# A change to a kernel

A Trainium2 kernel in raw Bass. Each change is traced through the code before it is run; then its result is given, and at the end why.

## The inputs

From the reference program:

~~~python
D_MODEL = 1024
BATCH = 1
SEQ = 256
DEPTH = 1
GRID_W = 64
CTX_LEN = 256
N_MIXERS = 2
A_HEADS = 4
A_DK = 128
A_DV = 256
N_DIR = 2
CHUNK = 64
D_FF = 2816
EPS = 1e-6
A_PROJ = 2 * A_HEADS * A_DK + A_HEADS * A_DV + D_MODEL + 2 * N_DIR * A_HEADS
N_A = sum(1 for i in range(DEPTH) if i % N_MIXERS == 0)
N_B = DEPTH - N_A
DEPTH_2 = 2
N_A_LAYERS = DEPTH_2 // 2
N_B_LAYERS = DEPTH_2 - N_A_LAYERS
N_SUBLAYERS = 3
GLA_HEADS = 4
GLA_DK = D_MODEL // 2 // GLA_HEADS
GLA_DV = D_MODEL // GLA_HEADS
GLA_GATE_RANK = 16
GLA_TAU = 16.0
GLA_CHUNK = 64
MLA_HEADS = 8
QK_NOPE = 128
QK_ROPE = 64
V_HEAD = 128
KV_LORA = 256
Q_LORA = 384
ROPE_THETA = 10000.0
Q_BLOCK = 128
MAX_POS_OFFSET = 1024
_drawn_inputs = setup_inputs
def setup_inputs(seed=0):
    out = dict(first_inputs(seed))
    for name, value in second_inputs(seed + 1).items():
        if name != "x":
            out[name + "_2"] = value
    return out
def setup_inputs(seed=0):
    import zlib
    import numpy as np
    out = dict(_drawn_inputs(seed))
    spreads = {}
    factors = {'g_ffn': 3.145,
     'a_head_gain': 5.197,
     'f_b_conv': 8.0,
     'kv_cond_b_2': 8.0,
     'mla_g_q_2': 3.983}
    for name, (base, spread) in spreads.items():
        noise = np.random.default_rng([zlib.crc32(name.encode()), seed]).standard_normal(out[name].shape)
        drawn = base * np.exp(spread * noise) if base else spread * noise
        out[name] = __import__('jax').numpy.asarray(drawn.astype(out[name].dtype))
    for name, factor in factors.items():
        out[name] = (out[name] * factor).astype(out[name].dtype)
    return out
~~~

## The kernel

This version passes the check below. Parts that the changes do not touch are left out, as marked.

~~~python
import concourse.bass as bass
from concourse import mybir
from contextlib import ExitStack
import numpy as np
D, SEQ, FF = 1024, 256, 2816
P = 128
DT = D // P
FT = FF // P
HEADS, DK, DV, CHUNK = 4, 128, 256, 64
MLA_HEADS, ROPE, Q_LORA = 8, 64, 384
EPS = 1e-6
TILES = 16
# ... lines 13 to 49 left out
_names = [("ident", P), ("ones", P), ("sel", 8 * P), ("madd", 4 * SEQ), ("reset", SEQ),
# ... lines 51 to 56 left out
def build(nc, w_stream, m_stream, w_gup, xT, ctxT, c_cols, c_row, c2_row, cols_d, const_d,
          pos_d, out_d):
# ... lines 59 to 62 left out
    with ctx:
# ... lines 64 to 66 left out
        def sem(name):
            if name not in sems:
                sems[name] = ctx.enter_context(nc.semaphore(name))
            return sems[name]
# ... lines 71 to 75 left out
        X = sb("X", [P, 2, D])
# ... lines 77 to 123 left out
        OUT = at("OUT", 52, [P, DT, SEQ])
# ... lines 125 to 172 left out
        banks = ctx.enter_context(nc.psum_tensor("bank", [P, 8, 512], f32))
        bank = [banks[:, b] for b in range(8)]
# ... lines 175 to 181 left out
        ident, ones = cst("ident"), cst("ones")
# ... lines 183 to 216 left out
        def act_first_half(act, c):
# ... lines 218 to 223 left out
            nc.scalar.activation(w_hi(c, 0, HALF), raw[:, c % RAW_SLOTS, 0:HALF], ACT.Copy).then_inc(s_hih, 1)
        def act_second_half(act, c):
            act.wait_ge(s_raw[c % RAW_SLOTS], 16 * (c // RAW_SLOTS + 1))
            nc.scalar.activation(w_hi(c, HALF, CW), raw[:, c % RAW_SLOTS, HALF:], ACT.Copy).then_inc(s_hi, 1)
# ... lines 228 to 236 left out
        def act_split(act, c):
# ... lines 238 to 242 left out
            nc.scalar.activation(w_hi(c, 0, CW), raw[:, c % RAW_SLOTS], ACT.Copy).then_inc(s_hi, 1)
        def act_half_split(act, c, half):
# ... lines 245 to 249 left out
            ins = nc.scalar.activation(w_hi(c, a, b), raw[:, c % RAW_SLOTS, a:b], ACT.Copy)
# ... lines 251 to 259 left out
        def mm(out, lhsT, rhs, start):
            return nc.tensor.matmul(out, lhsT, rhs, start=start, stop=True, skip_group_check=True)
        def mm3(out, c, s, rhi, rlo, start):
            wh, wl = w_hi(c, s * P, (s + 1) * P), w_lo(c, s * P, (s + 1) * P)
            mm(out, wh, rhi, start)
            mm(out, wh, rlo, False)
            return mm(out, wl, rhi, False)
        def mm3w(out, c, w, hi, lo, start):
            wh, wl = w_hi(c, w, w + 512), w_lo(c, w, w + 512)
            mm(out, hi, wh, start)
            mm(out, hi, wl, False)
            return mm(out, lo, wh, False)
        def mm3p(out, c, k, hi, lo, start):
# ... lines 273 to 275 left out
            mm(out, hi, wh, start)
            mm(out, hi, wl, False)
            return mm(out, lo, wh, False)
        def mm_rounded(out, c, s, both, start):
            return mm(out, w_hi(c, s * P, (s + 1) * P), both.rearrange("p a n -> p (a n)"), start)
        def mm_rest(out, c, s, hi):
            return mm(out[:, 0:SEQ], w_lo(c, s * P, (s + 1) * P), hi, False)
# ... lines 283 to 295 left out
        def pe_first_chunks(pe, u0, c):
            def out(n, m):
                return bank[4 + n][:, m * SEQ:(m + 1) * SEQ]
            def high(k, n, m):
                w = w_hi(c + n, (m * DT + k) * P, (m * DT + k + 1) * P)
                mm(out(n, m), w, hhi[:, k], k == 0 and m == 0)
                mm(out(n, m), w, hlo[:, k], False)
            def low(k, n, m):
                return mm(out(n, m), w_lo(c + n, (m * DT + k) * P, (m * DT + k + 1) * P), hhi[:, k], False)
# ... lines 305 to 392 left out
        def act_squares(act, n, src, wait=None, table=True):
# ... lines 394 to 412 left out
        def pe_first_stat(pe):
            pe.wait_ge(s_pair, 1)
            for j in range(2):
                ins = mm(bank[7][:, 0:SEQ], ones, SQF[:, j], j == 0)
# ... lines 417 to 421 left out
        def pe_ctx_stat(pe):
            pe.wait_ge(s_pair, 2)
            for j in range(2):
                ins = mm(stat_bank(N_CTX), ones, SQF[:, j], j == 0)
# ... lines 426 to 428 left out
        def pe_stat(pe, n):
# ... lines 430 to 432 left out
            for j in range(NORMS[n]):
                pe.wait_ge(s_sq, before + j + 1)
                ins = mm(stat_bank(n), ones, sq(n)[:, j], j == 0)
# ... lines 436 to 461 left out
            MODULATED[_name] = _n
            _n += 8 if _name in ("x1", "ctx") else 4 if _name == "kv" else 11
        def dve_modulate(dve, n, A, sh, stage, src, hi=hhi, lo=hlo):
            u0 = U[stage]
            dve.wait_ge(s_rstd, n + 1)
            for j in range(DT + 1):
                if j < DT:
                    if u0 or j >= 3:
                        dve.wait_ge(s_h, u0 + max(j - 2, 0))
                    nc.vector.scalar_tensor_tensor(out=T[:, j % 3], in0=src[:, j], scalar=A(j), in1=rs(n),
                                                   op0=ALU.mult, op1=ALU.mult).then_inc(s_t, 1)
                if j:
                    k = j - 1
                    dve.wait_ge(s_hhi, u0 + k + 1)
                    nc.vector.scalar_tensor_tensor(out=lo[:, k], in0=T[:, k % 3], scalar=sh(k),
                                                   in1=hi[:, k].bitcast(f32), op0=ALU.add,
                                                   op1=ALU.subtract).then_inc(s_h, 1)
        def act_modulate(act, sh, stage, hi=hhi, between=lambda j: None):
            t0 = MODULATED[stage]
            for j in range(DT):
                act.wait_ge(s_t, t0 + j + 1)
                nc.scalar.activation(hi[:, j], T[:, j % 3], ACT.Identity, bias=sh(j)).then_inc(s_hhi, 1)
                between(j)
        U, _n = {}, 0
        for _name in ("x1", "ctx", "lstm_y", "f0", "f1", "gla", "gla_y", "f2", "f3", "kv", "mla", "mla_y", "f4"):
            U[_name] = _n
            _n += 4 if _name == "kv" else 8 if _name in ("x1", "ctx", "lstm_y", "gla_y", "mla_y") else 12
        PIECES = ((0, 2), (2, 4), (4, 6), (6, 8))
        def first_ready(name, k):
            return U[name] + k // 2 + 1
        def second_ready(name, k):
            return U[name] + len(PIECES) + k + 1
        s_rr, s_tw, s_xu = sem("row_rstd"), sem("row_product"), sem("x_rows_updated")
        s_ysq, s_xsq, s_uu = sem("out_rows_squared"), sem("x_half_squared"), sem("half_mean_square")
        s_xg, s_x2 = sem("x_rows_weighted"), sem("x_second_half_squared")
        s_crow, s_cgo = sem("gate_row_loaded"), sem("gate_coefs_ready")
        s_cgt, s_gfin = sem("gate_coefs_turned"), sem("final_gain_row_loaded")
        s_grc, s_gst = sem("gate_rows_copied"), sem("gate_row_stored")
        s_xn, s_tpn = sem("x_rows_normalised"), sem("normalised_transposed")
        POSTS = [s for s in STAGES if s not in PLAIN]
        PRES = [NEXT[s] for s in STAGES if NEXT[s]]
        PRE = {"f0": (24, 32, 2), "f1": (M_COND[0], M_COND[0] + 8, 3), "gla": (M_COND[0] + 24, M_COND[0] + 32, 4),
               "f2": (M_COND[0] + 48, M_COND[0] + 56, 5), "f3": (M_COND[1], M_COND[1] + 8, 6),
               "mla": (M_COND[1] + 24, M_COND[1] + 32, 7), "f4": (M_COND[1] + 48, M_COND[1] + 56, 8),
               "kv": (M_KV, M_KV + 8, 9)}
        XU, _n = {}, 0
        for _s in STAGES:
            XU[_s] = _n
            _n += 8 if _s == "f0" else 4
        OUT_LAST = {"lstm": C_LSTM + 16, "gla": C_GLA + 16, "mla": C_MLA_OUT + 3}
        for _f in range(5):
            OUT_LAST[f"f{_f}"] = C_FFN[_f] + FFN_CHUNKS - 1
        def rn(kind, stage, t):
            return ROW_NORMS.index((kind, stage, t))
        def xrow(t, h):
            return X[:, t, h * 512:(h + 1) * 512]
        KEPT = ("f3", "mla")
        def turned(pre, t, j):
            b, n = (j // 2, j % 2) if t else (((6, 7, 6, 7) if pre in KEPT else (6, 7, 5, 6))[j // 2],
                                              j // 4 * 2 + j % 2)
            return bank[b][:, n * P:(n + 1) * P]
        def bank_turned(t, j):
            return 8 * t + j // 2 * 2 + 2
        def turned_from(pre):
            return 16 * (PRES.index(pre) if pre else len(PRES))
        def pe_pre(pe, pre, t, halves=(0, 1)):
            for half in halves:
                pe.wait_ge(s_xn, 4 * PRES.index(pre) + 2 * t + half + 1)
                for j in range(4 * half, 4 * half + 4):
                    if t == 0 and j == (4 if pre in KEPT else 6):
                        pe.wait_ge(s_t, MODULATED[pre] + 1)
                    if t == 0 and j == 6 and pre in KEPT:
                        pe.wait_ge(s_vt, PRES.index(pre) + 1)
                    nc.tensor.transpose(turned(pre, t, j), XN[:, j * P:(j + 1) * P], ident).then_inc(s_tpn, 1)
        s_dg = sem("last_rstd_diagonal")
        def turned_out(t, j):
            return bank[(6, 4)[t] + j // 4][:, (j % 4) * P:(j % 4 + 1) * P]
        def pe_turn_out(pe, t):
            for j in range(DT):
                if t == 0 and j % 4 == 0:
                    pe.wait_ge(s_xu, XU["f4"] + j // 4 + 1)
                if t == 0:
                    nc.tensor.transpose(turned_out(t, j), X[:, t, j * P:(j + 1) * P], ident).then_inc(s_tpn, 1)
                else:
                    mm(turned_out(t, j), X[:, t, j * P:(j + 1) * P], ident, j % 4 == 0)
        def pe_add_out(pe):
            pe.wait_ge(s_dg, 1)
            for j in range(DT):
# ... lines 550 to 556 stand in the diff
            dve.wait_ge(s_xsq, OTHERS.index(n) + 1)
            nc.vector.tensor_scalar(uu[:, n:n + 1], ss[:, n, 0:1], 1.0 / D, EPS, ALU.mult, ALU.add).then_inc(s_uu, 1)
        def act_half(act, n):
            alink(act, nc.scalar.activation(uu[:, n:n + 1], ss[:, n, 0:1], ACT.Identity, bias=eps[:, 0:1],
                                            scale=1.0 / D))
        def act_row_rstd(act, n, src, wait, out=False, between=None):
            for h in range(2):
                act.wait_ge(*wait(h))
                ins = nc.scalar.activation(junk, src(h), ACT.Square, accum_out=ss[:, n, h:h + 1])
                if out:
                    ysq[0] += 1
                    ins.then_inc(s_ysq, 1)
                    act.wait_ge(s_ysq, ysq[0])
                    if h == 0:
                        act_half(act, n)
                elif h:
                    alink(act, ins)
                else:
                    ins.then_inc(s_xsq, 1)
                    act.wait_ge(s_xsq, OTHERS.index(n) + 1)
                if h == 0 and between is not None:
                    between()
            if not out:
                act.wait_ge(s_uu, OTHERS.index(n) + 1)
# ... lines 581 to 588 stand in the diff
            for h in range(2):
                act.wait_ge(s_xu, x0 + h + 1)
                ins = nc.scalar.activation(junk, xrow(t, h), ACT.Square, accum_out=ss[:, nf, h:h + 1])
                if h:
                    ins.then_inc(s_x2, 1)
                    act.wait_ge(s_x2, t + 1)
                else:
                    ins.then_inc(s_xsq, 1)
                    act.wait_ge(s_xsq, xs + 1)
                act.wait_ge(s_xg, 2 * t + h + 1)
                ins = nc.scalar.activation(junk, XN[:, h * 512:(h + 1) * 512], ACT.Square,
                                           accum_out=ss[:, np_, h:h + 1])
                if h:
                    alink(act, ins)
                else:
                    ins.then_inc(s_xsq, 1)
                    act.wait_ge(s_xsq, xs + 2)
            act.wait_ge(s_uu, xs + 2)
            alink(act, nc.scalar.activation(rl[:, np_:np_ + 1], ss[:, np_, 1:2], ACT.Ln, bias=uu[:, np_:np_ + 1],
                                            scale=1.0 / D))
            nc.scalar.activation(rr[:, np_:np_ + 1], rl[:, np_:np_ + 1], ACT.Exp, scale=-0.5).then_inc(s_rr, 1)
            alink(act, nc.scalar.activation(rl[:, nf:nf + 1], uu[:, nf:nf + 1], ACT.Ln))
            nc.scalar.activation(rr[:, nf:nf + 1], rl[:, nf:nf + 1], ACT.Exp, scale=-0.5).then_inc(s_rr, 1)
        def act_boundary(act, stage):
            pre = NEXT[stage]
            for t in range(2):
                if stage not in PLAIN:
                    act_row_rstd(act, rn("post", stage, t), lambda h: out_bank(t, h),
                                 lambda h: (s_tw, 4 * STAGES.index(stage) + 3) if t and h == 0
                                 else out_ready(stage, t, h), True,
                                 (lambda: act_half_split(act, DQ, 0) if pre == "mla" else None) if t == 0
                                 else (lambda: act_scaled(act, pre, 0, (0, 1))) if pre
                                 else lambda: act_turned_out(act, 0))
                    if t and pre == "mla":
                        act_half_split(act, DQ, 1)
                    if t and pre:
                        act_scaled(act, pre, 0, (4, 5))
                        act_scaled(act, pre, 0, (6, 7))
                x0 = XU[stage] + 2 * t
                if stage == "f0":
                    act_two_norms(act, t)
                elif pre:
                    act_row_rstd(act, rn("pre", pre, t), lambda h: xrow(t, h), lambda h: (s_xu, x0 + h + 1))
                if pre:
                    if t == 0 and stage in PLAIN:
                        act_scaled(act, pre, 0, (0, 1))
                        act_scaled(act, pre, 0, (4, 5))
                        act_scaled(act, pre, 0, (6, 7))
                elif t:
                    n = rn("post", "f4", 1)
                    act.wait_ge(s_rr, n + 1)
                    nc.scalar.activation(XN[:, 0:P], ident, ACT.Copy, scale=rr[:, n:n + 1]).then_inc(s_dg, 1)
                    act_turned_out(act, 1)
            if pre == "mla":
                act_squares(act, N_KVL, lambda j: halves(4)[j], lambda j: (s_pe, LATENT + 1), False)
            if pre:
                act_scaled(act, pre, 1, range(DT))
        def four(x):
            return x.rearrange("p (a b) -> p a b", a=4)
        def act_scaled(act, name, t, tiles):
            m0, _, q = PRE[name]
            p0 = turned_from("f3" if name == "kv" else name)
            act.wait_ge(s_h, U[name] + (2 if name == "kv" else len(PIECES)) * t)
            for j in tiles:
                act.wait_ge(s_tpn, p0 + bank_turned(t, j))
                ins = nc.scalar.activation(TX[:, j], turned("f3" if name == "kv" else name, t, j), ACT.Identity, bias=mod[:, m0 + j:m0 + j + 1],
                                           scale=coef[:, q, j:j + 1])
                if len(tiles) == DT or j == tiles[-1]:
                    ins.then_inc(s_t, 1)
        def dve_scaled(dve, name, tiles):
            m0, _, q = PRE[name]
            dve.wait_ge(s_tpn, turned_from(name) + bank_turned(0, tiles[-1]))
            for j in tiles:
# ... lines 662 to 674 left out
        def dve_pre(dve, pre, t):
# ... lines 676 to 678 left out
            if p or t:
                dve.wait_ge(s_tpn, 16 * p + 8 * t)
# ... lines 681 to 701 left out
                    nc.vector.tensor_tensor(tok(hlo, k, 1), TX[:, k], tok(hhi, k, 1).bitcast(f32),
                                            ALU.subtract).then_inc(s_h, 1)
        twc = [0]
        def dve_product(dve, stage, t, h):
            si = STAGES.index(stage)
            if t == 0 and h == 0:
                dve.wait_ge(s_crow, 16 * (si + 1))
            if stage in PLAIN or (t, h) == (1, 0):
                dve.wait_ge(*out_ready(stage, t, h))
            else:
                dve.wait_ge(s_ysq, 4 * POSTS.index(stage) + 2 * t + h + 1)
            if t:
                dve.wait_ge(s_xu, XU[stage] + h + 1)
            twc[0] += 1
            nc.vector.tensor_tensor(TW[:, h], out_bank(t, h), crow[:, h * 512:(h + 1) * 512],
                                    ALU.mult).then_inc(s_tw, 1)
        def dve_update(dve, stage, t, behind=lambda h: None):
            if stage == "f0":
                dve.wait_ge(s_gfin, 16)
                dve.wait_ge(s_tpn, 16 * PRES.index("f1") + 8 * t)
            for h in range(2):
                dve.wait_ge(s_tw, twc[0] - 1 + h)
                if stage in PLAIN:
                    nc.vector.tensor_tensor(xrow(t, h), xrow(t, h), TW[:, h], ALU.add).then_inc(s_xu, 1)
                    if stage == "f0":
                        dve.wait_ge(s_xu, XU[stage] + 2 * t + h + 1)
                        nc.vector.tensor_tensor(XN[:, h * 512:(h + 1) * 512], xrow(t, h),
                                                gfin[:, h * 512:(h + 1) * 512], ALU.mult).then_inc(s_xg, 1)
                else:
                    n = rn("post", stage, t)
                    dve.wait_ge(s_rr, n + 1)
                    nc.vector.scalar_tensor_tensor(out=xrow(t, h), in0=TW[:, h], scalar=rr[:, n:n + 1],
                                                   in1=xrow(t, h), op0=ALU.mult, op1=ALU.add).then_inc(s_xu, 1)
                behind(h)
            if stage == "f0":
                nf, np_ = rn("fin", stage, t), rn("pre", "f1", t)
                dve.wait_ge(s_xsq, OTHERS.index(nf) + 1)
                link(dve, nc.vector.tensor_scalar(uu[:, nf:nf + 1], ss[:, nf, 0:1], 1.0 / D, EPS, ALU.mult, ALU.add))
                dve.wait_ge(s_xsq, OTHERS.index(np_) + 1)
                link(dve, nc.vector.tensor_scalar(uu[:, np_:np_ + 1], ss[:, np_, 0:1], 1.0 / D, None, ALU.mult))
                dve.wait_ge(s_x2, t + 1)
                nc.vector.scalar_tensor_tensor(out=uu[:, nf:nf + 1], in0=ss[:, nf, 1:2], scalar=1.0 / D,
                                               in1=uu[:, nf:nf + 1], op0=ALU.mult, op1=ALU.add).then_inc(s_uu, 1)
                dve.wait_ge(s_uu, OTHERS.index(nf) + 1)
                nc.vector.scalar_tensor_tensor(out=uu[:, np_:np_ + 1], in0=uu[:, nf:nf + 1], scalar=EPS,
                                               in1=uu[:, np_:np_ + 1], op0=ALU.mult, op1=ALU.add).then_inc(s_uu, 1)
        def dve_final_rows(dve, t):
            n = rn("fin", "f0", t)
            dve.wait_ge(s_rr, rn("pre", "f1", t) + 1)
            for h in range(2):
                nc.vector.scalar_tensor_tensor(out=xrow(t, h), in0=xrow(t, h), scalar=rr[:, n:n + 1],
                                               in1=gfin[:, h * 512:(h + 1) * 512], op0=ALU.mult,
                                               op1=ALU.mult).then_inc(s_xu, 1)
        def dve_boundary(dve, stage):
            pre = NEXT[stage]
            for t in range(2):
                if t == 0:
                    dve_product(dve, stage, 0, 0)
                elif pre:
                    dve_scaled(dve, pre, (2, 3))
                if t and pre:
                    dve_first_piece(dve, pre, 0)
                    dve_first_piece(dve, pre, 1)
                dve_product(dve, stage, t, 1)
                if t and pre:
                    dve_update(dve, stage, t, lambda h: dve_first_piece(dve, pre, 2 + h))
                elif t == 0 or stage != "f4":
                    dve_update(dve, stage, t)
                if pre and stage != "f0":
                    dve_half(dve, rn("pre", pre, t))
                if t == 0:
                    dve_product(dve, stage, 1, 0)
                if pre:
                    dve_pre(dve, pre, t)
# ... lines 776 to 781 stand in the diff
                dve_second_tiles(dve, pre)
        def pe_gate_row(pe, stage, out):
            pe.wait_ge(s_cgo, STAGES.index(stage) + 1)
            nc.tensor.transpose(out, gcol[:].rearrange("p a b -> p (a b)"), ident).then_inc(s_cgt, 1)
        def act_gate_row(act, stage, turned_rows):
            si = STAGES.index(stage)
            act.wait_ge(s_cgt, si + 1)
            if si:
                act.wait_ge(s_gst, 16 * (si + (si > 1)))
            nc.scalar.activation(grow[:], turned_rows, ACT.Copy).then_inc(s_grc, 1)
        def pool_gate_store(pool, stage):
            si = STAGES.index(stage)
            pool.wait_ge(s_grc, si + 1)
            pool.dma_start(gate_d[si], grow[DT * si:DT * si + DT]).then_inc(s_gst, 16)
            if stage == "f0":
                pool.dma_start(gate_d[8], grow[DT * 8:DT * 9]).then_inc(s_gst, 16)
        def pool_gate_load(pool, stage):
            si = STAGES.index(stage)
            pool.wait_ge(s_gst, 16 * (si + 1 + (si > 0)))
            if si:
                pool.wait_ge(s_tw, 4 * si)
            else:
                pool.wait_ge(s_arg, 4 * HEADS)
            pool.dma_start(crow, gate_d[si].rearrange("a b -> (a b)").partition_broadcast(P)).then_inc(s_crow, 16)
            if stage == "f0":
                pool.dma_start(gfin[:], gate_d[8].rearrange("a b -> (a b)").partition_broadcast(P)).then_inc(s_gfin, 16)
        def dve_mod_unit(dve, u):
            dve.wait_ge(s_mod[unit_slot(u)], 16 * unit_loads(u))
            if u in (0, COND_UNITS):
                dve.wait_ge(s_cb, 2 if u else 1)
            a = FIRST_MODS + u
            nc.vector.scalar_tensor_tensor(out=unit_row(u), in0=unit_row(u), scalar=1.0,
                                           in1=(cb if u < COND_UNITS else cb2)[:],
                                           op0=ALU.mult, op1=ALU.mult, accum_out=mod[:, a:a + 1]).then_inc(s_mused, 1)
        def mods(dve, n):
            for _ in range(n):
                dve_mod_unit(dve, units[0])
                units[0] += 1
        def dve_mod_bias(dve, a, b):
            dve.wait_ge(s_mused, b - FIRST_MODS)
            link(dve, nc.vector.tensor_tensor(mod[:, a:b], mod[:, a:b], cols[:, a:b], ALU.add))
        def dve_coef_pre(dve, q, scale_at, g, src=None):
            src = mod if src is None else src
            link(dve, nc.vector.scalar_tensor_tensor(out=coef[:, q], in0=src[:, scale_at:scale_at + DT], scalar=1.0,
                                                     in1=g, op0=ALU.add, op1=ALU.mult))
        def dve_gate_coef(dve, stage):
            si = STAGES.index(stage)
            if si:
                dve.wait_ge(s_cgt, si)
            if stage in PLAIN:
                a = 16 if stage == "lstm" else 40
                dve.wait_ge(s_mused, a + 8 - FIRST_MODS)
                if stage == "f0":
                    link(dve, nc.vector.tensor_copy(gcol[:, 8], col("g_final", 0, 8)))
                nc.vector.tensor_tensor(gcol[:, si], mod[:, a:a + 8], cols[:, a:a + 8], ALU.add).then_inc(s_cgo, 1)
                return
            layer, sub, w = {"f1": (0, 0, 0.5), "gla": (0, 1, 1.0), "f2": (0, 2, 0.5),
                             "f3": (1, 0, 0.5), "mla": (1, 1, 1.0), "f4": (1, 2, 0.5)}[stage]
            a = M_COND[layer] + (3 * sub + 2) * DT
            nc.vector.scalar_tensor_tensor(out=gcol[:, si], in0=mod[:, a:a + DT], scalar=w,
                                           in1=ng(layer, sub, 1), op0=ALU.mult, op1=ALU.mult).then_inc(s_cgo, 1)
        def dve_pre_coef(dve, pre):
            _, at_, q = PRE[pre]
            if pre == "f0":
                g = col("g_ffn", 0, 8)
            elif pre == "kv":
                g = col("kv_g", 0, DT)
            else:
                layer, sub = {"f1": (0, 0), "gla": (0, 1), "f2": (0, 2), "f3": (1, 0), "mla": (1, 1), "f4": (1, 2)}[pre]
                g = ng(layer, sub, 0)
            dve_coef_pre(dve, q, at_, g)
        def ng(layer, sub, post):
            return col("norm_g", ((layer * 3 + sub) * 2 + post) * DT, DT)
        def mcol(a):
# ... lines 856 to 880 left out
        def pe_ffn(pe, f):
# ... lines 882 to 893 left out
            def turn():
# ... lines 895 to 897 left out
                for n in range(2):
                    for m in range(2):
                        for t in range(2):
                            ins = nc.tensor.transpose(up_bank(n)[:, m * SEQ + t * P:m * SEQ + (t + 1) * P],
                                                      TW[:, t, n * SEQ + m * P:n * SEQ + (m + 1) * P], ident)
# ... lines 903 to 955 left out
        def act_ffn(act, f, rows=lambda t: None, after=()):
# ... lines 957 to 959 left out
            nc.scalar.activation(TW[:, 0], bank[4][:], ACT.Copy).then_inc(s_ub, 1)
# ... lines 961 to 965 left out
            nc.scalar.activation(TW[:, 1], bank[5][:], ACT.Copy).then_inc(s_ub, 1)
# ... lines 967 to 974 left out
            def part(t):
# ... lines 976 to 979 left out
                nc.scalar.activation(GU[:, t % 2], banks[:, b:b + 2, SEQ:], ACT.Copy).then_inc(s_part, 1)
            for t in range(FT):
# ... lines 982 to 1002 left out
                nc.scalar.activation(hid_hi[:, t], T[:, t % 3], ACT.Copy).then_inc(s_hidhi, 1)
# ... lines 1004 to 1080 left out
        s_out = sem("output_stored")
# ... lines 1082 to 1109 left out
        def pe_fill(pe, b, w, src, times):
            for _ in range(times):
                mm(bank[b][:, 0:src.shape[-1]], w, src, True)
        def pe_lstm(pe):
            c = C_LSTM
            def turn_x(n):
                t, h = GROUPS[n]
                for j in range(4):
                    ins = nc.tensor.transpose(bank[X_BANKS[n]][:, j * P:(j + 1) * P],
                                              XF[:, 4 * h + j, t * P:(t + 1) * P], ident)
# ... lines 1120 to 1123 left out
            for k in range(DT):
# ... lines 1125 to 1130 left out
                for g in range(4):
                    if g % 2 == 0:
                        pe.wait_ge((s_loh, s_lo)[g // 2], k + 1)
                    mm(bank[g][:], c4[:, k], w_hi(k, g * 512, (g + 1) * 512), k == 0)
                    ins = mm(bank[g][:], c4[:, k], w_lo(k, g * 512, (g + 1) * 512), False)
# ... lines 1136 to 1139 left out
            for g in range(4):
                pe.wait_ge((s_mrow, s_mrow2)[g // 2], g % 2 + 1)
                for m in range(4 * g, 4 * g + 4):
                    ins = nc.tensor.transpose(bank[7][:, SEQ + 4 * m:SEQ + 4 * m + 4], mrow[:, m * P:(m + 1) * P],
                                              ident[0:4, 0:4])
# ... lines 1145 to 1147 left out
            pe_fill(pe, 3, ident, XF[:, 0], 4)
# ... lines 1149 to 1180 left out
            def scores(h):
                if h:
                    pe.wait_ge(s_p, 2 * h)
                for st in range(4):
                    ins = mm(bank[st // 2][:, (st % 2) * SEQ:(st % 2 + 1) * SEQ], K[:, h, st * P:(st + 1) * P],
                             Q[:, h], True)
                ins.then_inc(s_s, 1)
            def head_rows(h, t):
                if h:
                    pe.wait_ge(s_y1, 2 * h + t - 1)
                for n, d in enumerate((1, 0)):
                    pe.wait_ge(s_p, 2 * h + n + 1)
                    keys_of = [st for st in range(4) if st < 2 or (st - 2 >= t if d else st - 2 <= t)]
                    for st in keys_of:
                        ins = mm(row_bank(t, d)[:, 0:DV + 1], EF[h % 2][:, d, st, t * P:(t + 1) * P], V[:, st, h],
                                 st == 0)
                ins.then_inc(s_num, 1)
            def turn_head(h):
# ... lines 1199 to 1201 left out
                for v in range(2):
                    for t in range(2):
                        ins = nc.tensor.transpose(turned_bank(h)[:, v * SEQ + t * P:v * SEQ + (t + 1) * P],
                                                  YB[:, h % 2, t, v * P:(v + 1) * P], ident)
# ... lines 1206 to 1220 left out
            for st in range(4):
                ins = nc.tensor.transpose(bank[1][:, st * 36:(st + 1) * 36], ut[:, st * P:(st + 1) * P],
                                          ident[0:36, 0:36])
            for t in range(2):
                ins = nc.tensor.transpose(bank[1][:, (4 + t) * 36:(5 + t) * 36], th[:, t * P:(t + 1) * P],
                                          ident[0:36, 0:36])
# ... lines 1227 to 1256 left out
        def act_lstm(act):
# ... lines 1258 to 1263 left out
            for n in range(2):
                nc.scalar.activation(c4[:, :, 2 * n:2 * n + 1], scol[:, :, n:n + 1], ACT.Copy).then_inc(s_c4h, 1)
# ... lines 1266 to 1268 left out
            def x_tokens(n):
                act.wait_ge(s_xt, n + 1)
                t, h = GROUPS[n]
                nc.scalar.activation(xrow(t, h), bank[X_BANKS[n]][:], ACT.Copy).then_inc(s_xc, 1)
# ... lines 1273 to 1282 left out
            for g in (2, 3):
                act.wait_ge(*((s_mg, 3) if g == 2 else (s_pe, DT)))
                nc.scalar.activation(mrow[:, g * 512:(g + 1) * 512], bank[g][0:4], ACT.Copy).then_inc(s_mrow2, 1)
# ... lines 1286 to 1297 left out
            def values_read(half):
                act.wait_ge(s_pe, c + 7 + 2 * half)
                for b in (1, 3):
                    nc.scalar.activation(V[:, b, 2 * half:2 * half + 2, 0:DV],
                                         bank[b + 4 * half][:].rearrange("p (h v) -> p h v", h=2), ACT.Copy)\
# ... lines 1303 to 1325 left out
            def gate_read(j):
                act.wait_ge(s_pe, c + 9 + j + 1)
                nc.scalar.activation(flat(OS[:, 2 * j:2 * j + 2]), bank[(3, 2)[j % 2]][:], ACT.Copy).then_inc(s_os, 1)
# ... lines 1329 to 1343 left out
            def round_head(h):
                for j in (2 * h, 2 * h + 1):
                    act.wait_ge(s_y, j + 1)
                    nc.scalar.activation(hhi[:, j], T[:, j % 4], ACT.Copy).then_inc(s_hhi, 1)
# ... lines 1348 to 1392 left out
        def dve_lstm(dve):
# ... lines 1394 to 1415 left out
            nc.vector.tensor_reduce(CG[:, 0:2 * FIRST_MODS],
                                    bank[7][:, SEQ:SEQ + 4 * FIRST_MODS].rearrange("p (m t) -> p m t", t=2), AX.X, ALU.add)\
# ... lines 1418 to 1647 left out
        def pe_gla(pe):
# ... lines 1649 to 1668 left out
            for h in range(HEADS):
                ins = mm(bank[4 + h // 2][:, (h % 2) * SEQ:(h % 2 + 1) * SEQ], wgu[:, h * DK:(h + 1) * DK], glow[:],
# ... lines 1671 to 1685 left out
            def scores(h):
# ... lines 1687 to 1691 left out
                for t in range(2):
                    tt = slice(t * P, (t + 1) * P)
                    mm(bank[0][:, tt], GK[:, h, tt], GQ[:, h, tt], t == 0)
                if h == 0:
                    pe_gate_row(pe, "gla", bank[1][:, 256:256 + P])
                for t in range(2):
                    tt = slice(t * P, (t + 1) * P)
                    ins = nc.tensor.transpose(bank[1][:, tt], GKU[:, h, tt], ident)
                ins.then_inc(s_att, 1)
            def updates(h):
# ... lines 1702 to 1704 left out
                for n in range(3):
                    half = slice(64 * (n % 2), 64 * (n % 2) + 64)
                    ins = mm(upd(n), kut[h % 2][half, n // 2], GV[half, n // 2, h * DV:(h + 1) * DV], n < 2)
                ins.then_inc(s_upd, 1)
            def output(h):
# ... lines 1710 to 1718 left out
                for v in range(2):
                    for t in range(2):
                        mm(o[:, v * SEQ + t * P:v * SEQ + (t + 1) * P],
                           GV[:, t, h * DV + v * P:h * DV + (v + 1) * P], att[h % 2][:, t], v == 0 and t == 0)
                    for n in range(1, 4):
                        ins = mm(o[:, v * SEQ + n * CHUNK:v * SEQ + (n + 1) * CHUNK],
# ... lines 1725 to 1757 left out
        def act_gla(act):
# ... lines 1759 to 1763 left out
            nc.scalar.activation(GV[:, 0, 0:512], bank[4][:], ACT.Copy).then_inc(s_gvb, 1)
            act_split(act, c + 3)
            act.wait_ge(s_pe, c + 2)
            nc.scalar.activation(GV[:, 1, 0:512], bank[5][:], ACT.Copy).then_inc(s_gvb, 1)
# ... lines 1768 to 1786 left out
            def keys_read(h):
# ... lines 1788 to 1790 left out
                nc.scalar.activation(flat(kut[h % 2][:]), bank[1][:, 0:SEQ], ACT.Copy).then_inc(s_kut, 1)
# ... lines 1792 to 1797 left out
            def round_head(h):
                for j in (2 * h, 2 * h + 1):
                    act.wait_ge(s_y, 2 * HEADS + j + 1)
                    nc.scalar.activation(hhi[:, j], T[:, j % 2], ACT.Copy).then_inc(s_hhi, 1)
# ... lines 1802 to 1936 left out
        def act_latent(act, l0, n, hi=lhi):
            for j in range(n):
                act.wait_ge(s_lt, l0 + j + 1)
                nc.scalar.activation(hi[:, j], T[:, j], ACT.Copy).then_inc(s_lhi, 1)
# ... lines 1941 to 2031 left out
        def act_kv(act):
# ... lines 2033 to 2038 left out
            for b in (1, 3):
                nc.scalar.activation(flat(KN[:, 2 * b:2 * b + 2]), bank[KEY_BANKS[b]][:], ACT.Copy).then_inc(s_kn, 1)
# ... lines 2041 to 2045 left out
            for t, half, b in VALUE_BANKS[1::2]:
                nc.scalar.activation(VM[:, t, half * 512:(half + 1) * 512], bank[b][:], ACT.Copy).then_inc(s_vm, 1)
# ... lines 2048 to 2072 left out
        def pe_mla(pe):
# ... lines 2074 to 2087 left out
            def scores(h):
# ... lines 2089 to 2092 left out
                for qb in range(2):
# ... lines 2094 to 2096 left out
                    mm(o, QN[:, h, qq], KN[:, h, 0:w], qb == 0)
                    ins = mm(o, QR[:, h % 4 // 2, h // 4, qq], KRM[:, h % 4, 0:w], False)
# ... lines 2099 to 2101 left out
            def transposes(h):
# ... lines 2103 to 2109 left out
                for n in range(3):
                    ins = nc.tensor.transpose(bank[6][:, n * P:(n + 1) * P], SC[:, h % 3, n * P:(n + 1) * P], ident)
                ins.then_inc(s_pt, 1)
            def values(h):
# ... lines 2114 to 2118 left out
                mm(o[:, 0:P], v(0), PT[:, h % 2, 0:P], True)
                mm(o[:, P:], v(0), PT[:, h % 2, P:2 * P], False)
                mm(o[:, P:], v(1), PT[:, h % 2, 2 * P:], False).then_inc(s_pv, 1)
# ... lines 2122 to 2146 left out
        def act_mla(act):
            c = C_MLA_OUT
            act_split(act, UQ2)
            for b in range(4):
# ... lines 2151 to 2153 left out
                nc.scalar.activation(flat(QN[:, 2 * b:2 * b + 2]), bank[QUERY_BANKS[b]][:], ACT.Copy).then_inc(s_qn, 1)
            def round_head(h):
                act.wait_ge(s_pv, h + 1)
                nc.scalar.activation(hhi[:, h], mla_out(h), ACT.Copy).then_inc(s_hhi, 1)
# ... lines 2158 to 2165 left out
            for h in range(MLA_HEADS):
# ... lines 2167 to 2171 left out
                nc.scalar.activation(PT[:, h % 2], bank[6][:, 0:3 * P], ACT.Copy).then_inc(s_ptr, 1)
# ... lines 2173 to 2182 left out
        def dve_mla(dve):
# ... lines 2184 to 2189 left out
            def softmax(h):
# ... lines 2191 to 2197 left out
                for qb in range(2):
                    ins = nc.vector.tensor_reduce(mx[:, h % 2, qb:qb + 1], SC[:, h % 3, qb * P:qb * P + P * (qb + 1)],
                                                  AX.X, ALU.max)
# ... lines 2201 to 2231 left out
        def pe_rest(pe):
            pe_swiglu(pe, 1)
            pe_gla(pe)
            pe_swiglu(pe, 2)
            pe_swiglu(pe, 3)
            pe_kv(pe)
            pe_mla(pe)
            pe_swiglu(pe, 4)
        def act_rest(act):
            act_swiglu(act, 1)
            act_gla(act)
            act_swiglu(act, 2)
            act_swiglu(act, 3)
            act_kv(act)
            act_mla(act)
            act_swiglu(act, 4)
        def dve_rest(dve):
            dve_swiglu(dve, 1)
            dve_gla(dve)
            dve_swiglu(dve, 2)
            dve_swiglu(dve, 3)
            dve_kv(dve)
            dve_mla(dve)
            dve_swiglu(dve, 4)
        @block.tensor
        def _(pe):
            pe_lstm(pe)
            pe_pre(pe, "f0", 0)
            pe_swiglu(pe, 0)
            pe_rest(pe)
        @block.scalar
        def _(act):
            act_lstm(act)
            act_boundary(act, "lstm")
            act_swiglu(act, 0)
            act_rest(act)
        @block.vector
        def _(dve):
            dve_lstm(dve)
            dve_boundary(dve, "lstm")
            dve_swiglu(dve, 0)
            dve_rest(dve)
        @block.sync
        def _(sp):
            sp.dma_start(ccol[:], c_cols).then_inc(s_in[0], 16)
            unit = [0]
            def rows(n):
                for u in range(unit[0], min(n, N_UNITS)):
                    if unit_ahead(u) is not None:
                        sp.wait_ge(s_mused, unit_ahead(u) + 1)
                    sp.dma_start(unit_row(u), m_stream[u]).then_inc(s_mod[unit_slot(u)], 16)
                    unit[0] = u + 1
            def chunks(a, b):
                for c in range(a, b):
                    if c >= RAW_SLOTS:
                        sp.wait_ge(s_pe, c - RAW_SLOTS + 1)
                    a = 0
                    if c in s_rawh:
                        a = HALF
                        sp.dma_start(raw[:, c % RAW_SLOTS, 0:a], w_stream[STREAM[c], :, 0:a]).then_inc(s_rawh[c], 16)
                    sp.dma_start(raw[:, c % RAW_SLOTS, a:], w_stream[STREAM[c], :, a:])\
                        .then_inc(s_raw[c % RAW_SLOTS], 16)
                    if c in EARLY and c not in (C_FFN[2], C_KV + 1):
                        continue
                    ahead = units_ahead[c - 2] if c > DT + 3 else -2
                    rows(ahead + (3 if ahead >= COND_UNITS else 2))
            chunks(0, 4)
            sp.dma_start(XF[:], xT).then_inc(s_in[3], 16)
            sp.dma_start(con[:, 0:2 * P], const_d[:, 0:2 * P]).then_inc(s_in[6], 16)
            chunks(4, 8)
            sp.dma_start(cols[:], cols_d).then_inc(s_in[1], 16)
            chunks(8, 10)
            sp.dma_start(XC[:], ctxT).then_inc(s_in[2], 16)
            chunks(10, 12)
# ... lines 2306 to 2317 stand in the diff
            pool.dma_start(cb[:], c_row.partition_broadcast(P)).then_inc(s_in[4], 16)
            pool.wait_ge(s_mt, 1)
            for d in range(2):
                pool.dma_start(decay_d[:, d], mt[32 * d:32 * d + HEADS]).then_inc(s_dst, 16)
            pool.wait_ge(s_dst, 32)
            pool.wait_ge(s_h, U["ctx"] + DT)
            for n, rows in enumerate((T, SGC)):
                pool.dma_start(rows[:].rearrange("p a b -> p (a b)"),
                               decay_d[2 * n:2 * n + 2].rearrange("h d t -> (h d t)").partition_broadcast(P))\
                    .then_inc(s_bc[n], 16)
            pool_gate_store(pool, "lstm")
            pool.wait_ge(s_in[5], 16)
            pool.dma_start(cb2, c2_row.partition_broadcast(P)).then_inc(s_c2, 16)
            pool_gate_load(pool, "lstm")
            for stage in STAGES[1:]:
                pool_gate_store(pool, stage)
                pool_gate_load(pool, stage)
def _feature_cols(a):
    import numpy as np
    return np.asarray(a).reshape(-1, P).T
def _tiles(w):
    k, m = w.shape
    return w.reshape(k // P, P, m // P, P).transpose(1, 2, 0, 3)
def _by_output(w):
    return _tiles(w).reshape(P, -1, CW).transpose(1, 0, 2)
def _by_input(w):
    return _tiles(w).transpose(0, 2, 1, 3).reshape(P, -1, CW).transpose(1, 0, 2)
def _wide(w):
    k, m = w.shape
    return w.reshape(k // P, P, m // 512, 512).transpose(1, 2, 0, 3).reshape(P, -1, CW).transpose(1, 0, 2)
def _up_pairs(w):
    k = w.shape[0]
    t = _tiles(w).reshape(P, 2, FT, k // P, P)
    return t.transpose(0, 2, 1, 3, 4).reshape(P, FT, CW).transpose(1, 0, 2)
def _padded(a, width):
    import numpy as np
    out = np.zeros(a.shape[:-1] + (width,), a.dtype)
    out[..., :a.shape[-1]] = a
    return out
def _constants():
    import numpy as np
    con = np.zeros((P, N_CONST), np.float32)
    def put(name, a):
        at, w = CON[name]
        con[:a.shape[0], at:at + w] = a.reshape(a.shape[0], -1)
    put("ident", np.eye(P, dtype=np.float32))
    put("ones", np.ones((P, P), np.float32))
    sel = np.zeros((36, 8, P), np.float32)
    for d in range(2):
        for h in range(4):
            sel[32 * d + h, d * 4 + h] = 1
    put("sel", sel)
    s, t = np.arange(P)[:, None], np.arange(SEQ)[None, :]
    no = np.float32(-1e30)
    madd = np.zeros((P, 2, 2, SEQ), np.float32)
    for st in range(2):
        madd[:, 0, st] = np.where(s + P * st <= t, 0, no)
        madd[:, 1, st] = np.where(s + P * st >= t, 0, no)
    put("madd", madd)
    put("reset", np.broadcast_to((np.arange(SEQ) % CHUNK != 0).astype(np.float32), (P, SEQ)))
    i = np.arange(P)[None, :]
    causal = ((s <= i) & (s // CHUNK == i // CHUNK)).astype(np.float32)
    put("causal", np.concatenate([causal, causal], axis=1))
    put("amask", np.concatenate([np.where(i <= s, 0, no), np.zeros((P, P)), np.where(i <= s, 0, no)], axis=1))
    return con
def kernel(**inputs):
    import numpy as np
    import concourse.bacc as bacc
    from concourse.bass_utils import run_bass_kernel_spmd as run
    v = {k: np.asarray(a) for k, a in inputs.items()}
    w_in, w_gla = v["a_w_in"][0], v["gla_w_in_2"][0]
    gates = w_in[:, 3072:]
    wg = np.zeros((D, P), np.float32)
# ... lines 2391 to 2446 left out
    build(nc, **args, out_d=out)
    y = run(nc, [arrays], core_ids=[0]).results[0]["y"]
    return np.ascontiguousarray(np.asarray(y).transpose(2, 1, 0)).reshape(1, SEQ, D)
~~~

## The check

Each version is built for the chip and then run in the instruction-level simulator with its race detector on. The run must end, and the outputs must be finite and agree with the reference within bounds. A version can fail by a data race, a semaphore race, a deadlock, NaN or inf, wrong values, a read of memory that it has not written, or a refusal by the build. The simulator fills memory that was never written with NaN and refuses most reads of bytes that still belong to an earlier tile.

## Change 1, to the kernel above

~~~diff
--- before.py
+++ after.py
@@ -550,7 +550,7 @@
                 if j % 4 == 0:
                     pe.wait_ge(s_tw, 4 * STAGES.index("f4") + 3 + j // 4)
                 mm(turned_out(1, j), TW[:, j // 4, (j % 4) * P:(j % 4 + 1) * P], XN[:, 0:P], False).then_inc(s_tpn, 1)
-        s_fo = sem("output_tile_copied")
+        s_fo, s_fb = sem("output_tile_copied"), sem("output_quarter_copied")
         ysq = [0]
         OTHERS = [n for n, (kind, _, _) in enumerate(ROW_NORMS) if kind != "post"]
         def dve_half(dve, n):
@@ -581,8 +581,14 @@
             alink(act, nc.scalar.activation(rl[:, n:n + 1], ss[:, n, 1:2], ACT.Ln, bias=uu[:, n:n + 1], scale=1.0 / D))
             nc.scalar.activation(rr[:, n:n + 1], rl[:, n:n + 1], ACT.Exp, scale=-0.5).then_inc(s_rr, 1)
         def act_turned_out(act, t):
-            act.wait_ge(s_tpn, turned_from(None) + 8 * t + 8)
-            nc.scalar.activation(OUT[:, 4:8, t * P:(t + 1) * P], four(bank[(7, 5)[t]][:]), ACT.Copy).then_inc(s_fo, 1)
+            if t == 0:
+                act.wait_ge(s_tpn, turned_from(None) + 8)
+                nc.scalar.activation(OUT[:, 4:8, 0:P], four(bank[7][:]), ACT.Copy).then_inc(s_fo, 1)
+                return
+            act.wait_ge(s_tpn, turned_from(None) + 14)
+            nc.scalar.activation(OUT[:, 4:6, P:], four(bank[5][:])[:, 0:2], ACT.Copy).then_inc(s_fb, 1)
+            act.wait_ge(s_fb, 1)
+            act.dma_start(out_d[:, 4:6, P:], OUT[:, 4:6, P:]).then_inc(s_out, 16)
         def act_two_norms(act, t):
             nf, np_ = rn("fin", "f0", t), rn("pre", "f1", t)
             x0, xs = XU["f0"] + 2 * t, OTHERS.index(nf)
@@ -776,6 +782,9 @@
                 else:
                     dve.wait_ge(s_tpn, turned_from(None) + 8 * t + 4)
                     nc.vector.tensor_copy(OUT[:, 0:4, t * P:(t + 1) * P], four(bank[(6, 4)[t]][:])).then_inc(s_fo, 1)
+                    if t:
+                        dve.wait_ge(s_tpn, turned_from(None) + 16)
+                        nc.vector.tensor_copy(OUT[:, 6:8, P:], four(bank[5][:])[:, 2:4]).then_inc(s_fo, 1)
             if pre == "mla":
                 dve_split(dve, DQ)
             if pre:
@@ -2306,12 +2315,10 @@
             sp.dma_start(con[:, 2 * P:], const_d[:, 2 * P:]).then_inc(s_in[5], 16)
             chunks(12, N_CHUNKS)
             rows(N_UNITS)
-            for t in range(2):
-                for b in range(2):
-                    sp.wait_ge(s_fo, 2 * t + 2)
-                    sp.dma_start(out_d[:, 4 * b:4 * b + 4, t * P:(t + 1) * P],
-                                 OUT[:, 4 * b:4 * b + 4, t * P:(t + 1) * P]).then_inc(s_out, 16)
-            sp.wait_ge(s_out, 64)
+            for n, t, a, b in ((2, 0, 0, 4), (2, 0, 4, 8), (3, 1, 0, 4), (4, 1, 6, 8)):
+                sp.wait_ge(s_fo, n)
+                sp.dma_start(out_d[:, a:b, t * P:(t + 1) * P], OUT[:, a:b, t * P:(t + 1) * P]).then_inc(s_out, 16)
+            sp.wait_ge(s_out, 80)
         @block.gpsimd
         def _(pool):
             pool.wait_ge(s_lo, C_LSTM + 1)
~~~

### Trace

1. Hunks, in order.
 - Line 553: adds semaphore `s_fb` beside `s_fo`.
 - `act_turned_out`: for t=0, bank 7 goes to OUT[:, 4:8, 0:128] as before. For t=1, it now waits for `s_tpn` base+14, copies columns 0:256 of bank 5 to OUT[:, 4:6, 128:], increments `s_fb`, waits on it, and starts a DMA on the scalar queue that adds 16 to `s_out`.
 - `dve_boundary`: for t=1 a second copy after `s_tpn` base+16, columns 256:512 of bank 5 to OUT[:, 6:8, 128:], increments `s_fo`.
 - `sync` tail: four stores with `s_fo` waits 2, 2, 3, 4; final wait on `s_out` is 80.

2. `s_fb`. The name is created by `sem(...)` inside `build`, before any use. It has one increment, `.then_inc(s_fb, 1)`, and one wait, `act.wait_ge(s_fb, 1)`. The increment rides on the activation itself, so it fires on completion, and the DMA after it reads landed bytes. The semaphore total cannot be formed from the printed lines; growth is one.

3. Shapes. `four(bank[5][:])` is [128, 4, 128]; `[:, 0:2]` is [128, 2, 128], as are `OUT[:, 4:6, P:]` and `out_d[:, 4:6, P:]`. `[:, 2:4]` matches `OUT[:, 6:8, P:]`. ScalarE and VectorE may both read PSUM and write SBUF, and a plain DMA from the scalar queue reads SBUF. The operands are legal.

4. Coverage of the output. For t=0: tiles 0:4 and 4:8. For t=1: 0:4 and 6:8 on sync, 4:6 on scalar. All eight tiles of both halves are stored once, with no overlap. Five DMAs of 16 give 80, which the last wait asks for in full, so mixing two queues on `s_out` does no harm: only the complete sum meets it.

5. Which increments of `s_fo` can meet each wait? There are four: DVE t=0, ACT t=0, DVE t=1 (tiles 0:4), DVE t=1 (tiles 6:8). Could the two late DVE increments arrive before ACT's one and satisfy `n = 3` or `n = 2` early? The first late DVE copy waits for base+12. Increments 9 to 16 come from `pe_add_out`, which begins with `pe.wait_ge(s_dg, 1)`. ACT raises `s_dg` from the diagonal activation, issued after `act_turned_out(act, 0)`, which runs as `between` at t=1, h=0. The ScalarE queue is strict FIFO, so the t=0 copy precedes it. At the late copies the count is therefore already 2, then 3, then 4 in DVE order. Those waits name definite increments.

6. Deadlock. ACT at t=1 issues the diagonal, then waits for base+14. PE needs `s_dg` and `s_tw` values `4 * STAGES.index("f4") + 3` and `+ 4`, from `dve_product`. In `dve_boundary`, the t=1 products come before the OUT copy, and for f4 with t=1 `dve_update` is skipped. PE's j=6 and j=7 wait on nothing of ACT's or DVE's new instructions. DVE's wait for base+16 is thus met, and sync's waits follow. No cycle appears.

7. Bank 5 on the PE side. `turned_out(1, j)` is `bank[4 + j // 4]`, at columns (j % 4)*128. So j=0..3 fill bank 4, and j=4, 5, 6, 7 fill bank 5 at columns 0, 128, 256, 384. `pe_turn_out(pe, 1)` writes without increments; `pe_add_out` then accumulates into the same places, each matmul with `.then_inc(s_tpn, 1)`. Increments land as j=0 → base+9, j=3 → base+12, j=4 → base+13, j=5 → base+14, j=6 → base+15, j=7 → base+16.

8. What holds PE back between j=5 and j=6? The only wait in that loop is under `if j % 4 == 0`, so it falls at j=0 and j=4. After j=5, PE issues j=6 and j=7 at once, both writing bank 5, all 128 partitions. ACT is released by exactly base+14, the completion of j=5, and then reads columns 0:256 of bank 5. Nothing orders this read before or after matmuls j=6 and j=7.

9. Do disjoint columns save it? The bytes differ: ACT reads 0:256 and PE writes 256:512. The Trainium skill, on its PSUM page, says that a TensorE write and a ScalarE read of one bank and quadrant at the same time raise a collision even with disjoint columns, that the hardware does not arbitrate, and that the guard must be by bank. All four quadrants are shared here. The old wait, `turned_from(None) + 8 * t + 8`, gave base+16 at t=1, after the last write to bank 5. The new value 14 removes that order.

10. The read by DVE against the read by ACT. DVE waits for base+16 and reads columns 256:512 of bank 5; ACT has been reading 0:256 since base+14. DVE does not wait on `s_fb`, and ACT does not wait on `s_fo`. Two engines thus read one bank unordered; the same page counts reads against reads as a collision. The surrounding code does take such care: `dve_product` waits on `s_ysq` after ACT's squares of the same `out_bank`, and ACT waits on `s_tw` for t=1, h=0. In `pe_pre`, the j=6 transpose into bank 6 waits on `s_t`, after ACT has read columns 0:256 of that bank.

11. Bank 4 at t=1. DVE waits for base+12, which is j=3, the last write to bank 4; PE has moved to bank 5. ACT does not touch bank 4 then. This one is properly separated, as is bank 7 at t=0 with its wait for base+8.

12. Values. The quarters read at 14 and 16 are finished sums at their own columns, so the numbers would be right if no collision disturbed them.

13. Weighing. Counts, coverage, shapes and progress all hold. The fault met first is ACT's read of bank 5, released at base+14 while the PE matmuls j=6 and j=7 still write that bank with no order; the DVE and ACT reads of bank 5 come second. A small doubt remains whether the detector sees a bank conflict at disjoint columns. The forecast is a data race in the form of a PSUM bank conflict.

Verdict before the run: it fails with a data race (chance of passing: 7 in 100).

### Result

The version failed with a data race.

~~~text
PsumBankConflict: PSUM bank conflict (core 0): Activation READ(bank) and the earlier PE WRITE(bank) both use PSUM bank 5, partitions 0-31, and nothing orders them: the earlier instruction is PE instruction #7172 and engine Activation is only synchronized with PE instructions through #7170.
Prior Instruction I-8124 :  PE Matmult out=[dt.float32@bank_set+2944:[[4096, 128], [1, 128]]] in=[dt.float32@XN_59_set:[[1024, 128], [1, 128]], dt.float32@SGC_set+896:[[1024, 128], [1, 128]]] start_tensor_calc=False stop_tensor_calc=True tile_size=(128, 128) tile_position=(0, 0)  update:S[normalised_transposed]++1
Current Instruction I-10615 : ACT Activation wait:S[normalised_transposed]>=126 out=[dt.float32@OUT_62_set+1152:[[2048, 128], [256, 2], [1, 128]]] in=[dt.float32@bank_set+2560:[[4096, 128], [1, 256]], 0, 1, 0] func=ActivationFunctionType.Copy  update:S[output_quarter_copied]++1
~~~

## Why change 1 failed

Another version passed the same check. Against the failing version:

~~~diff
--- before.py
+++ after.py
@@ -535,15 +535,20 @@
                     nc.tensor.transpose(turned(pre, t, j), XN[:, j * P:(j + 1) * P], ident).then_inc(s_tpn, 1)
         s_dg = sem("last_rstd_diagonal")
         def turned_out(t, j):
+            if t and j >= 6:
+                return bank[0][:, (j - 6) * P:(j - 5) * P]
             return bank[(6, 4)[t] + j // 4][:, (j % 4) * P:(j % 4 + 1) * P]
         def pe_turn_out(pe, t):
-            for j in range(DT):
+            for j in range(6 if t else DT):
                 if t == 0 and j % 4 == 0:
                     pe.wait_ge(s_xu, XU["f4"] + j // 4 + 1)
                 if t == 0:
                     nc.tensor.transpose(turned_out(t, j), X[:, t, j * P:(j + 1) * P], ident).then_inc(s_tpn, 1)
                 else:
                     mm(turned_out(t, j), X[:, t, j * P:(j + 1) * P], ident, j % 4 == 0)
+            if t == 0:
+                for j in (6, 7):
+                    mm(turned_out(1, j), X[:, 1, j * P:(j + 1) * P], ident, j == 6)
         def pe_add_out(pe):
             pe.wait_ge(s_dg, 1)
             for j in range(DT):
@@ -784,7 +789,7 @@
                     nc.vector.tensor_copy(OUT[:, 0:4, t * P:(t + 1) * P], four(bank[(6, 4)[t]][:])).then_inc(s_fo, 1)
                     if t:
                         dve.wait_ge(s_tpn, turned_from(None) + 16)
-                        nc.vector.tensor_copy(OUT[:, 6:8, P:], four(bank[5][:])[:, 2:4]).then_inc(s_fo, 1)
+                        nc.vector.tensor_copy(OUT[:, 6:8, P:], four(bank[0][:])[:, 0:2]).then_inc(s_fo, 1)
             if pre == "mla":
                 dve_split(dve, DQ)
             if pre:
~~~

The new ACT wait, `turned_from(None) + 14`, is the message's 126, so the base is 112. In `pe_add_out` each t=1 matmul increments `s_tpn`, and 126 is the completion of j=5, PE #7170. PE's only waits there are `s_dg` and, under `if j % 4 == 0`, `s_tw`, so j=6 and j=7 follow j=5 unheld. The pair named: PE #7172 writes `bank_set+2944` (5 × 512 + 384, bank 5, j=7), while ACT reads 256 columns from `bank_set+2560`, the start of bank 5. Nothing orders them; the old wait of base+16 did.

Disjoint columns do not help. The deciding rule, from the PSUM skill page and confirmed by the message's "both use PSUM bank 5, partitions 0-31", is that PSUM is guarded per bank × quadrant.

The repair sends t=1 tiles 6 and 7 to `bank[0]` in `turned_out`, seeds them from `pe_turn_out(pe, 0)`, and moves DVE's copy to `bank[0]`. After 126 PE no longer writes bank 5 in this loop, so this is a cure. These writes come after the wait on `s_xu` in `pe_turn_out(pe, 0)`; which earlier instructions use bank 0 stands partly in left-out lines.

A chip is at risk too: the skill page measures TensorE-write against ScalarE-read as `PSUM_COLLISION` (status 1004) with wrong reads, disjoint columns included. Whether the two overlap in time here was not run.

The trace in hindsight. Steps 7 to 9 decided it: base+14 is j=5, two more matmuls write bank 5 unheld, and the bank rather than the columns is the unit. The message agrees: 112 + 14 = 126, synchronized through #7170, conflict with #7172. It settles step 13's doubt about disjoint columns.

Step 10's second fault, ACT and DVE both reading bank 5 unordered, was not reported; it is likely real by the skill page. The passing version lacks it, since DVE reads bank 0. Step 7 relies on a call of `pe_turn_out(pe, 1)` that stands in left-out lines.

To carry over. When a PSUM evacuation is split so that one engine starts at an earlier semaphore count, check that no later matmul writes, and no other engine reads, that same bank before the read ends, even at disjoint columns.
